# A change to a kernel

A Trainium2 kernel in Tile. Each change is traced through the code before it is run; then its result is given, and at the end why.

## The inputs

From the reference program:

~~~python
D_MODEL = 1024
BATCH = 1
SEQ = 1024
DEPTH = 1
HEAD_DIM = 64
SSM_WIDTH = 3 * D_MODEL // 8
FFT_WIDTH = D_MODEL // 4
ATT_WIDTH = D_MODEL - SSM_WIDTH - FFT_WIDTH
SSM_GROUP = 16
SSM_GROUPS = SSM_WIDTH // SSM_GROUP
SSM_STATE = 64
FFT_HEADS = FFT_WIDTH // HEAD_DIM
N_Q_HEADS = ATT_WIDTH // HEAD_DIM
N_KV_HEADS = 2
GQA_GROUP = N_Q_HEADS // N_KV_HEADS
KV_WIDTH = N_KV_HEADS * HEAD_DIM
IN_WIDTH = SSM_WIDTH + FFT_WIDTH + ATT_WIDTH + 2 * KV_WIDTH
WINDOW = 128
BLOCK = 128
KV_SPAN = 3 * BLOCK
D_FF = ((8 * D_MODEL // 3 + 255) // 256) * 256
DT_MIN = 1e-3
DT_MAX = 1e-1
RMS_EPS = 1e-6
NEG_INF = -1e30
N_BRANCHES = 4
BRANCH_WIDTH = D_MODEL // N_BRANCHES
LRU_CONV = 4
LRU_BLOCKS = 8
LRU_BLOCK = BRANCH_WIDTH // LRU_BLOCKS
LRU_C = 8.0
POOL_WINDOWS = (2, 4, 8, 16)
POOL_GROUP = BRANCH_WIDTH // len(POOL_WINDOWS)
HGRN_HEADS = 4
HGRN_DK = BRANCH_WIDTH // HGRN_HEADS
HGRN_DV = BRANCH_WIDTH // HGRN_HEADS
HGRN_CHUNK = 64
SCONV_WIDTH = 3
D_FF_2 = 4 * D_MODEL
def setup_inputs(seed=0):
    out = dict(first_inputs(seed))
    for name, value in second_inputs(seed + 1).items():
        if name != "x":
            out[name + "_2"] = value
    return out
def setup_inputs(seed=0):
    import zlib
    import numpy as np
    out = dict(_drawn_inputs(seed))
    spreads = {}
    factors = {'lam_re': 200.0,
     'conv_b': 8.0,
     'lru_b_a_2': 64.0,
     'lru_b_x_2': 30.236,
     'hgrn_norm_2': 14.111,
     'lam_im': 64.0,
     'log_dt': 45.984,
     'b_re': 45.0,
     'b_im': 46.184,
     'c_re': 44.528,
     'c_im': 43.184,
     'lru_conv_b_2': 4.29,
     'pool_scale_2': 3.91}
    for name, (base, spread) in spreads.items():
        noise = np.random.default_rng([zlib.crc32(name.encode()), seed]).standard_normal(out[name].shape)
        drawn = base * np.exp(spread * noise) if base else spread * noise
        out[name] = jnp.asarray(drawn.astype(out[name].dtype))
    for name, factor in factors.items():
        out[name] = (out[name] * factor).astype(out[name].dtype)
    return out
~~~

## The kernel

This version passes the check below. Parts that the changes do not touch are left out, as marked.

~~~python
import math
from contextlib import ExitStack
import numpy as np
import concourse.bacc as bacc
import concourse.bass as bass
import concourse.tile as tile
from concourse import mybir
from concourse.bass_utils import run_bass_kernel_spmd
F32 = mybir.dt.float32
F32R = mybir.dt.float32r
I32 = mybir.dt.int32
BF16 = mybir.dt.bfloat16
AF = mybir.ActivationFunctionType
ALU = mybir.AluOpType
PSUM = bass.MemoryType.PSUM
DRAM = bass.MemoryType.DRAM
P = 128
T = 1024
H = 512
KT = 8
EPS = 1e-6
NG = 24
MAGIC = 12582912.0
# ... lines 24 to 31 left out
PC = {}
# ... lines 33 to 42 left out
NPC = _n
class K:
    pass
def drive(*streams):
    live = [[g, float(n), 0.0, None] for g, n in streams]
    while live:
# ... lines 49 to 51 left out
        try:
            c = next(s[0])
        except StopIteration:
            live.remove(s)
            continue
        if callable(c):
            s[3] = c
        else:
            s[2] += c
def finish(gen):
    drive((gen, 1.0))
class Tagged:
    def __init__(self, pool, bufs):
        self.pool, self.bufs = pool, bufs
    def tile(self, shape, dt, tag, name):
        return self.pool.tile(shape, dt, tag=tag, bufs=self.bufs[tag], name=name)
class Cut:
    def __init__(self, t):
        self.t, self.n = t, 0
    def tile(self, shape, dt, tag=None, name=None):
        o, self.n = self.n, self.n + shape[1]
        t = self.t[:, o:o + shape[1]]
        return t if dt == F32 else t.bitcast(dt)
    def next(self, n):
        return lambda: self.tile([P, n], F32)
def rr(ap):
    return ap.bitcast(F32)
class Weights:
    AHEAD = 1
    def __init__(self, k, src, n, first=0):
        self.k, self.src, self.n = k, src, n
        self.loaded = self.pos = first
        self.parts = {}
    def _prep(self, i, room=None):
        nc, pool = self.k.nc, self.k.wp
        r = pool.tile([P, KT, P], F32, tag="raw", bufs=2, name=f"wraw{i}")
        nc.sync.dma_start(out=r, in_=self.src[i])
        if room:
            hi, lo = (room(F32R).rearrange("p (m c) -> p m c", c=P) for _ in range(2))
        else:
            hi = pool.tile([P, KT, P], F32R, tag="whi", bufs=3, name=f"whi{i}")
            lo = pool.tile([P, KT, P], F32R, tag="wlo", bufs=3, name=f"wlo{i}")
        nc.scalar.copy(hi, r)
        nc.vector.tensor_tensor(out=lo, in0=r, in1=rr(hi), op=ALU.subtract)
        self.parts[i] = (hi, lo)
    def next(self, n=1, room=None):
        while self.loaded < min(self.pos + n + self.AHEAD, self.n):
            self._prep(self.loaded, room if self.pos + 2 <= self.loaded < self.pos + n else None)
            self.loaded += 1
        out = [self.parts.pop(self.pos + j) for j in range(n)]
        self.pos += n
        return out if n > 1 else out[0]
def mm3(nc, ps, rhs, halves, first=True, last=True):
    cut = lambda h: h if isinstance(h, slice) else S2H[h]
    n = len(rhs)
    for i, (wh, wl, xh, xl) in enumerate(rhs):
        a, z = first and i == 0, last and i == n - 1
        for h in halves:
            nc.tensor.matmul(ps(h), lhsT=wh, rhs=xh[:, cut(h)], start=a, stop=False)
        for h in halves:
            nc.tensor.matmul(ps(h), lhsT=wh, rhs=xl[:, cut(h)], start=False, stop=False)
        for h in halves:
            nc.tensor.matmul(ps(h), lhsT=wl, rhs=xh[:, cut(h)], start=False, stop=z)
def lin(k, ps, wsub, act, halves=(0, 1)):
    hi, lo = wsub
    mm3(k.nc, ps,
        [(hi[:, i], lo[:, i], act[0][i], act[1][i]) for i in range(KT)], halves)
def new_act(k):
    hi = [k.ap.tile([P, T], F32R, tag=f"ah{i}", name=f"acth{i}") for i in range(KT)]
    lo = [k.ap.tile([P, T], F32R, tag=f"al{i}", name=f"actl{i}") for i in range(KT)]
    return hi, lo
def split(k, hi, lo, x):
    k.nc.scalar.copy(hi, x)
    k.nc.vector.tensor_tensor(out=lo, in0=x, in1=rr(hi), op=ALU.subtract)
def rsqrt(V, r, ms, t):
    M, Ad = ALU.mult, ALU.add
    V.tensor_scalar(out=r.bitcast(I32), in0=ms.bitcast(I32), scalar1=-0.5, scalar2=float(0x5F3759DF), op0=M, op1=Ad)
    for _ in range(3):
        newton(V, r, ms, t)
def newton(V, r, ms, t):
    M, Ad = ALU.mult, ALU.add
    V.scalar_tensor_tensor(out=t, in0=r, scalar=-0.5, in1=r, op0=M, op1=M)
    V.tensor_tensor(out=t, in0=t, in1=ms, op=M)
    V.scalar_tensor_tensor(out=r, in0=t, scalar=1.5, in1=r, op0=Ad, op1=M)
def row_rstd(k, srcs):
    nc, V = k.nc, k.nc.vector
    n = len(srcs)
    st = k.sm.tile([P, 4, 2], F32, tag="st", bufs=4, name="st")
    ss, ms, r, t = (st[:, j, 0:n] for j in range(4))
    for j, s in enumerate(srcs):
        nc.scalar.activation(k.bd["junk"](), s, AF.Square, accum_out=ss[:, j:j + 1])
    nc.scalar.activation(t, ss, AF.Sqrt, scale=1.0 / T, bias=k.eps)
    V.tensor_scalar(out=ms, in0=ss, scalar1=1.0 / T, scalar2=EPS, op0=ALU.mult, op1=ALU.add)
    V.reciprocal(out=r, in_=t)
    newton(V, r, ms, t)
    return r
def post_pair(k, ys, xs, gg, dst):
    nc, V = k.nc, k.nc.vector
    r = row_rstd(k, ys)
    for j, y in enumerate(ys):
        V.scalar_tensor_tensor(out=y, in0=y, scalar=r[:, j:j + 1], in1=gg, op0=ALU.mult, op1=ALU.mult)
        V.tensor_tensor(out=y, in0=y, in1=xs[j], op=ALU.add)
        nc.sync.dma_start(out=dst[j], in_=y)
def scaled_T(k, ys, ps_of):
    nc = k.nc
    r = row_rstd(k, ys)
    dg = []
    for j in range(2):
        dg.append(k.bd["dg"]())
        nc.scalar.mul(dg[j], k.ident, r[:, j:j + 1])
    for q in range(2):
        ps = ps_of()
        for i in range(4):
            kt = 4 * q + i
            for j in range(2):
                nc.tensor.matmul(ps[:, i, j * P:(j + 1) * P], lhsT=ys[j][:, kt * P:(kt + 1) * P], rhs=dg[j], start=True, stop=True)
        for i in range(4):
            yield 4 * q + i, ps[:, i]
def pre_pair(k, ys, pr, A, sh, act):
    nc, V = k.nc, k.nc.vector
    o = slice(pr * 256, pr * 256 + 256)
    for kt, ps in scaled_T(k, ys, lambda: k.pmm.tile([P, 4, 256], F32, tag="pmm", name="ps_tr")):
        hi, lo = act[0][kt][:, o], act[1][kt][:, o]
        a = A[:, kt:kt + 1]
        if sh is None:
            nc.scalar.activation(hi, ps, AF.Copy, scale=a)
            V.scalar_tensor_tensor(out=lo, in0=ps, scalar=a, in1=rr(hi), op0=ALU.mult, op1=ALU.subtract)
        else:
            u = k.bd["u"]()
            nc.scalar.activation(u, ps, AF.Identity, scale=a, bias=sh[:, kt:kt + 1])
            split(k, hi, lo, u)
class Boundary:
    def __init__(self, k, src, dst, gg, A, sh, act):
        self.k, self.src, self.dst, self.gg_row, self.A, self.sh, self.act = k, src, dst, gg, A, sh, act
        self.xs = {}
    def load(self, tt):
        if tt < 8:
            self.xs[tt] = self.k.bd["xl"]()
            self.k.nc.sync.dma_start(out=self.xs[tt], in_=self.src[tt])
    def start(self):
        self.gg = self.k.bd["gg"]()
        self.k.nc.sync.dma_start(out=self.gg, in_=self.gg_row)
        self.load(0)
        self.load(1)
    def row(self, Y, tt):
# ... lines 197 to 199 left out
        elif tt % 2:
            t = (tt - 1, tt)
        else:
            return
        ys = [Y[i] for i in t]
        post_pair(k, ys, [self.xs[i] for i in t], self.gg, [self.dst[i] for i in t])
        for i in t:
            self.load(i + 2)
        if self.act is not None:
            pre_pair(k, ys, tt // 2, self.A, self.sh, self.act)
def rows(k, parts, lhs, tt, ps, start=True, stop=True):
    nc = k.nc
    o = slice(tt * P, (tt + 1) * P)
    n = len(parts)
    for i in range(n):
        a, z = start and i == 0, stop and i == n - 1
        wh, wl = (a_.rearrange("p m c -> p (m c)") for a_ in parts[i])
        xh, xl = (a_[:, o] for a_ in lhs[i])
        for c in range(2):
            nc.tensor.matmul(ps[c], lhsT=xh, rhs=wh[:, S2H[c]], start=a, stop=False)
        for c in range(2):
            nc.tensor.matmul(ps[c], lhsT=xh, rhs=wl[:, S2H[c]], start=False, stop=False)
        for c in range(2):
            nc.tensor.matmul(ps[c], lhsT=xl, rhs=wh[:, S2H[c]], start=False, stop=z)
def rows_sum(k, ps, y, first):
    for c in range(2):
        o = y[:, S2H[c]]
        if first:
            k.nc.scalar.copy(o, ps[c])
        else:
            k.nc.vector.tensor_tensor(out=o, in0=o, in1=ps[c], op=ALU.add)
def row_halves(k):
    return [k.psm.tile([P, H], F32, tag="psm", name="ps_row") for _ in range(2)]
def row_pair(k):
    p = k.pmm.tile([P, T], F32, tag="pmm", name="ps_rows")
    return [p[:, S2H[c]] for c in range(2)]
def rows_group(k, w, lhs, Y, first, bnd=None, n_early=0):
    n = len(lhs)
    parts = w.next(n, k.bd["spare"] if n > 2 else None)
    if bnd is not None:
        bnd.start()
    early = {}
    for tt in range(n_early):
        early[tt] = (row_halves if tt < 2 else row_pair)(k)
        rows(k, parts[:2], lhs[:2], tt, early[tt], stop=False)
    for tt in range(8):
        if tt in early:
            ps = early[tt]
            rows(k, parts[2:], lhs[2:], tt, ps, start=False)
        else:
            ps = row_halves(k)
            rows(k, parts, lhs, tt, ps)
        rows_sum(k, ps, Y[tt], first)
        if bnd is not None:
            bnd.row(Y, tt)
def halves(k, w, act, n=2):
    ws = w.next(n)
    ps = [[k.psm.tile([P, H], F32, tag="psm", name="ps_half") for _ in range(2)] for _ in range(n)]
    for o, h in ((slice(0, 512), 0), (slice(512, 768), 1), (slice(768, 1024), 1)):
        for t in range(n):
            lin(k, lambda _: ps[t][h][:, o.start - h * H:o.stop - h * H], ws[t], act, (o,))
    return ps
def ffn(k, w, n_groups, up, bnd):
    Y = [k.t4.tile([P, T], F32, tag="y4", bufs=KT, name=f"y{m}") for m in range(8)]
    pend = None
    for G in range(n_groups):
        g = [tuple(k.t4.tile([P, T], F32R, tag="g4", bufs=8, name=n) for n in ("ghi", "glo")) for _ in range(2)]
        up(G, g)
        if pend is not None and G < n_groups - 1:
            rows_group(k, w, pend, Y, G == 1)
            pend = None
        pend = (pend or []) + g
    rows_group(k, w, pend, Y, False, bnd, 3)
def ffn1(k, w, act, bnd):
# ... lines 274 to 288 left out
    def up(G, g):
        for j in range(2):
            f = 2 * G + j
            cg, cv = (k.t4.tile([P, T], F32, tag="c4", bufs=4, name=n) for n in ("cg", "cv"))
            if f == 0:
                pg, pv = halves(k, w, act)
            else:
                pg, pv = ([k.pmm.tile([P, T], F32, tag="pmm", name=n)] for n in ("ps_g", "ps_v"))
# ... lines 297 to 304 left out
def ffn2(k, w, act, bnd):
    nc, V = k.nc, k.nc.vector
    def up(G, g):
        first = halves(k, w, act) if G == 0 else None
        for j in range(2):
            r = k.t4.tile([P, T], F32, tag="c4", bufs=4, name="rl")
            if G == 0:
                ps = first[j]
            else:
                ps = [k.pmm.tile([P, T], F32, tag="pmm", name="ps_u")]
# ... lines 315 to 321 left out
def gemv1(k, i, r):
    nc = k.nc
    nc.sync.dma_start(out=r, in_=k.A["wa"][i])
    nc.vector.tensor_tensor_reduce(out=r, in0=r, in1=k.crow, scale=1.0, scalar=0.0, op0=ALU.mult, op1=ALU.add,
                                   accum_out=k.mod[:, i:i + 1])
def mod_rest(k, room):
    V = k.nc.vector
    for i in range(16, 48):
        gemv1(k, i, room(i))
        yield 1.0
    V.tensor_tensor(out=k.mod[:, 16:48], in0=k.mod[:, 16:48], in1=k.pcall("b_ada")[:, 16:48], op=ALU.add)
    V.tensor_tensor(out=k.cols[:, 8:16], in0=modcol(k, 2), in1=k.pcall("g_post_mix"), op=ALU.mult)
    V.scalar_tensor_tensor(out=k.cols[:, 16:24], in0=modcol(k, 4), scalar=1.0, in1=k.pcall("g_pre_ffn"), op0=ALU.add, op1=ALU.mult)
    V.tensor_tensor(out=k.cols[:, 24:32], in0=modcol(k, 5), in1=k.pcall("g_post_ffn"), op=ALU.mult)
    for j, o in ((0, 8), (1, 24)):
        k.nc.sync.dma_start(out=k.rows[j:j + 1].rearrange("a (m p) -> p (a m)", p=P), in_=k.cols[:, o:o + 8])
def modcol(k, i):
    return k.mod[:, 8 * i:8 * i + 8]
def small_exp(k, pool, x, shape, tag, minus_one=False):
    nc, V = k.nc, k.nc.vector
    mk = lambda n: pool.tile(shape, F32, tag=f"{tag}_{n}", name=f"{tag}_{n}")
    n, f, p, e = mk("n"), mk("f"), mk("p"), mk("e")
    ei = pool.tile(shape, I32, tag=f"{tag}_i", name=f"{tag}_i")
# ... lines 345 to 367 left out
NS = 48
def s5_tables(k, sp, tmp):
    nc, V = k.nc, k.nc.vector
    s = sp.tile([P, 3, NS], F32, name="s5s")
    nc.sync.dma_start(out=s, in_=k.A["s5s"].rearrange("p a g d -> p a (g d)"))
    lr, li, ld = s[:, 0], s[:, 1], s[:, 2]
    mk = lambda n, shape=(P, NS): sp.tile(list(shape), F32, name="s5_" + n)
# ... lines 375 to 381 left out
    def reduce(o, n):
        V.tensor_scalar(out=n, in0=o, scalar1=INV2PI, scalar2=MAGIC, op0=M, op1=Ad)
        V.tensor_scalar(out=n, in0=n, scalar1=MAGIC, scalar2=None, op0=Su)
        for c in (C2PI_1, C2PI_2, C2PI_3):
            V.scalar_tensor_tensor(out=o, in0=n, scalar=-c, in1=o, op0=M, op1=Ad)
        V.tensor_scalar(out=o, in0=o, scalar1=3.1415925, scalar2=-3.1415925, op0=ALU.min, op1=ALU.max)
# ... lines 388 to 402 left out
    are, aim = mk("are"), mk("aim")
# ... lines 404 to 408 left out
    u0, u1 = (tmp.tile([P, 8, NS], F32, tag="t2", name=f"s5_u{j}") for j in (0, 1))
    def cmul(ore, oim, a, b, t0, t1):
        tt(t0, a[0], b[0], M)
        tt(t1, a[1], b[1], M)
        tt(ore, t0, t1, Su)
        tt(t0, a[0], b[1], M)
        tt(t1, a[1], b[0], M)
        tt(oim, t0, t1, Ad)
# ... lines 417 to 439 left out
    q = [sp.tile([P, NS, 8], F32, name=f"s5_q{c}") for c in (0, 1)]
# ... lines 441 to 451 left out
    e = [sp.tile([P, NS, 8], F32, name=f"s5_e{c}") for c in (0, 1)]
# ... lines 453 to 455 left out
        pr, pi = (v(pw[:, c], d)[:, :, es] for c in (0, 1))
# ... lines 457 to 460 left out
    return dict(q=q, e=e, r8=r8, w8=w8)
def s5(k, sp, tb, U):
    nc, V = k.nc, k.nc.vector
    M, Ad, Su = ALU.mult, ALU.add, ALU.subtract
    t2 = lambda n: k.t2.tile([P, 512], F32, tag="t2", name="s5" + n)
    ps_ = lambda n, shape=(P, 512): k.ps5.tile(list(shape), F32, tag="psm", name="ps_" + n)
    zs = sp.tile([P, 352], F32, name="c_z")
    nc.sync.dma_start(out=zs, in_=k.A["c_z"])
    jm = sp.tile([P, P], F32, name="c_j")
    nc.sync.dma_start(out=jm, in_=k.A["c_j"])
    kio = sp.tile([P, P], F32, name="c_k")
    nc.sync.dma_start(out=kio, in_=k.A["c_k"])
    def inputs(s, c):
        c.kt = sp.tile([P, 2, 8, 16], F32, tag="kt", bufs=1, name="kt")
        c.cts, c.wvs = [], []
        dd = sp.tile([16, 8, 16], F32, tag="dd", bufs=1, name="dd")
        V.tensor_tensor(out=dd, in0=k.ident[0:16, 0:16].unsqueeze(1).to_broadcast([16, 8, 16]),
                        in1=k.pcall("dskip")[0:16, 8 * s:8 * s + 8].unsqueeze(2).to_broadcast([16, 8, 16]), op=M)
        for b in range(4):
            g0 = 8 * s + 2 * b
            bb = sp.tile([P, 2, 4, 16], F32, tag="bb", bufs=2, name="bb")
            nc.sync.dma_start(out=bb, in_=k.A["s5b"][g0 // 2])
            ct = sp.tile([P, 3, 2, 16], F32, tag="ct", bufs=5, name="ct")
# ... lines 484 to 504 left out
    def within(c):
        c.tm = k.tm([P, 8, 8, 16])
        for hf in range(2):
            tp = ps_("t", (P, 4, P))
            for ii in range(4):
                i = 4 * hf + ii
                for d, off in ((0, 112 + 16 * (7 - i)), (1, 112 - 16 * i)):
                    nc.tensor.matmul(tp[:, ii], lhsT=zs[:, off:off + P], rhs=c.kt[:, d].rearrange("p g c -> p (g c)"),
                                     start=d == 0, stop=d == 1)
            for ii in range(4):
                nc.scalar.copy(c.tm[:, :, 4 * hf + ii], tp[:, ii].rearrange("p (g c) -> p g c", c=16))
            yield 1.0
    def begin(s, c, b, q):
# ... lines 518 to 522 left out
        L3 = sp.tile([P, 4, 192], F32, tag="l3", bufs=2, name="l3")
# ... lines 524 to 548 left out
    def scan(q):
        q.y = t2("y")
        x, y = q.x, q.y
        V.tensor_tensor(out=x, in0=q.cs, in1=q.vp, op=M)
        V.tensor_tensor(out=y, in0=q.sn, in1=q.jp, op=M)
        V.tensor_tensor(out=x, in0=x, in1=y, op=Su)
        for n in range(4):
            o = slice(n * P, (n + 1) * P)
            rv = tb["r8"][:, q.n0 + n:q.n0 + n + 1].to_broadcast([P, P])
            ya, xa = (y[:, o], x[:, o]) if n % 2 == 0 else (y[:, o][:, ::-1], x[:, o][:, ::-1])
            V.tensor_tensor_scan(out=ya, data0=rv, data1=xa, initial=0.0, op0=M, op1=Ad)
        yield 1.0
# ... lines 561 to 594 left out
def fourier(k, fp, y):
    nc, V = k.nc, k.nc.vector
    M, Ad, Su = ALU.mult, ALU.add, ALU.subtract
    ps_ = lambda n, shape=(P, 512): k.pat.tile(list(shape), F32, tag="sc", name="ps_" + n)
# ... lines 599 to 611 left out
    ps = ps_("cw", (P, 2, 2, P))
# ... lines 613 to 630 left out
    AB = [k.scr(0, c).rearrange("p (t e) -> p t e", t=4) for c in range(2)]
# ... lines 632 to 651 left out
        mp = ps_("m", (P, 1))
        for tt in range(4):
            nc.tensor.matmul(mp, lhsT=AB[0][:, tt, t * P:(t + 1) * P], rhs=k.altc, start=tt == 0, stop=False)
        nc.tensor.matmul(mp, lhsT=a5[:, t * P:(t + 1) * P], rhs=alt[:, 0:1], start=False, stop=True)
# ... lines 656 to 661 left out
def attention(k, sp, q, kt, vt):
# ... lines 663 to 667 left out
    nsink = sp.tile([P, 6], F32, name="nsink")
    V.tensor_scalar(out=nsink, in0=sink, scalar1=-1.0, scalar2=None, op0=ALU.mult)
    room = [(5, 0), (5, 1), (6, 0), (6, 1), (0, 0), (0, 1)]
    def begin(n, c):
        c.k0, c.k1 = max(n - 1, 0), min(n + 2, 8)
        c.n, c.nk = n, (c.k1 - c.k0) * P
        sm = sp.tile([P, 4, 6], F32, tag="asm", bufs=3, name="asm")
        c.nm, c.es, c.den, c.rd = (sm[:, j] for j in range(4))
        c.ss = [k.scr(*room[3 * (n % 2) + t])[:, 0:768].rearrange("p (w s) -> p w s", w=2) for t in range(3)]
    def score(c, h):
        t, w = divmod(h, 2)
        n, nk, s = c.n, c.nk, c.ss[t]
        b0 = (c.k0 - n + 1) * P
        o = slice(64 * w, 64 * w + 64)
        ps = k.psm.tile([P, 384], F32, tag="psm", name="ps_s")
        nc.tensor.matmul(ps[:, :nk], lhsT=q[t][o, n * P:(n + 1) * P], rhs=kt[o, c.k0 * P:c.k1 * P], start=True, stop=True)
        V.tensor_tensor_reduce(out=s[:, w, :nk], in0=ps[:, :nk], in1=bias[t][:, w, b0:b0 + nk], scale=1.0,
                               scalar=nsink[:, h:h + 1], op0=ALU.add, op1=ALU.min, accum_out=c.nm[:, h:h + 1])
    def exp(c, h):
        s = c.ss[h // 2][:, h % 2, :c.nk]
        nc.scalar.activation(s, s, AF.Exp, scale=-1.0, bias=c.nm[:, h:h + 1], accum_out=c.den[:, h:h + 1])
        if h == 5:
            V.tensor_tensor(out=c.es, in0=sink, in1=c.nm, op=ALU.add)
            nc.scalar.activation(c.es, c.es, AF.Exp)
    def turn(c, h):
        t, w = divmod(h, 2)
        tp = k.pat.tile([P, 384], F32, tag="sc", name="ps_pt")
        pt = sp.tile([P, 384], F32, tag="pt", bufs=2, name="pt")
        for b in range(c.k1 - c.k0):
            nc.tensor.transpose(tp[:, b * P:(b + 1) * P], c.ss[t][:, w, b * P:(b + 1) * P], k.ident)
        nc.scalar.copy(pt[:, :c.nk], tp[:, :c.nk])
        return pt
    def weigh(c, h, pt):
        nb = c.k1 - c.k0
        w = h % 2
        for b in range(nb):
            nc.tensor.matmul(c.op[:, h], lhsT=pt[:, b * P:(b + 1) * P], rhs=vt[:, c.k0 + b, 64 * w:64 * w + 64], start=b == 0, stop=b == nb - 1)
    def end(c):
        n = c.n
        V.tensor_tensor(out=c.den, in0=c.den, in1=c.es, op=ALU.add)
        V.reciprocal(out=c.rd, in_=c.den)
        os = sp.tile([P, 384], F32, tag="os", bufs=1, name="os")
        V.tensor_tensor(out=os.rearrange("p (h v) -> p h v", h=6), in0=c.op, in1=c.rd.unsqueeze(2).to_broadcast([P, 6, 64]), op=ALU.mult)
        tp = k.pat.tile([P, 3, P], F32, tag="sc", name="ps_ot")
        for t in range(3):
            nc.tensor.transpose(tp[:, t], os[:, t * P:(t + 1) * P], k.ident)
        for t in range(3):
            nc.scalar.copy(q[t][:, n * P:(n + 1) * P], tp[:, t])
# ... lines 716 to 721 left out
    for n in range(8):
# ... lines 723 to 727 left out
        c.op = k.pat.tile([P, 6, 64], F32, tag="o", name="ps_o")
# ... lines 729 to 743 left out
def to_chunks(k, uj, u):
    d = k.dp.tile([8, P, P], F32, tag="uj", bufs=3, name="uj_d")
    k.nc.sync.dma_start(out=d.rearrange("j p k -> p j k"), in_=uj)
    k.nc.sync.dma_start(out=u.rearrange("p g k -> p (g k)"), in_=d.rearrange("j (c g) k -> (j c) (g k)", c=16))
def s5_out(k, U, y):
    nc, V = k.nc, k.nc.vector
    wg = [k.t2.tile([P, 3, P], F32, tag="t2", name="wglu") for _ in range(3)]
    for i in range(3):
        nc.sync.dma_start(out=wg[i], in_=k.A["wglu"][:, i])
    for s in range(3):
        d = k.dp.tile([8, P, P], F32, tag=f"uy{s}", name=f"uy{s}")
        nc.sync.dma_start(out=d.rearrange("j (c g) k -> (j c) (g k)", c=16), in_=U[s].rearrange("p g k -> p (g k)"))
        nc.sync.dma_start(out=U[s], in_=d.rearrange("j p k -> p j k"))
    for m in range(3):
        hi, lo = y(m)
        for h in range(2):
            j = slice(4 * h, 4 * h + 4)
            ps = k.psm.tile([P, 4, P], F32, tag="psm", name="ps_glu")
            for i in range(3):
                nc.tensor.matmul(ps, lhsT=wg[i][:, m], rhs=U[i][:, j], start=i == 0, stop=i == 2)
            sg, o = (k.t2.tile([P, 4, P], F32, tag="t2", name=n) for n in ("sg", "so"))
# ... lines 765 to 768 left out
def start(k, w, act, xp, room):
    nc, V = k.nc, k.nc.vector
    k.bd = dict(junk=lambda: xp.tile([P, T], BF16, name="junk"))
    xs = []
    for tt in range(8):
        x = xp.tile([P, T], F32, name=f"x{tt}")
        nc.sync.dma_start(out=x, in_=k.A["x"][tt])
        xs.append(x)
    nc.sync.dma_start(out=k.crow, in_=k.A["cb"])
    ws = w.next(2)
    for pr in range(4):
        r = row_rstd(k, xs[2 * pr:2 * pr + 2])
        for j in range(2):
            x = xs[2 * pr + j]
            V.tensor_scalar(out=x, in0=x, scalar1=r[:, j:j + 1], scalar2=None, op0=ALU.mult)
    ps = [k.pmm.tile([P, T], F32, tag="pmm", name="ps_z") for _ in range(2)]
    A = k.cols[:, 0:8]
    for kt in range(KT):
        for i in (kt, 8 + kt):
            gemv1(k, i, room())
            V.tensor_tensor(out=k.mod[:, i:i + 1], in0=k.mod[:, i:i + 1], in1=k.pc("b_ada", i), op=ALU.add)
        V.scalar_tensor_tensor(out=A[:, kt:kt + 1], in0=k.mod[:, 8 + kt:9 + kt], scalar=1.0, in1=k.pc("g_pre_mix", kt),
                               op0=ALU.add, op1=ALU.mult)
        for h in range(2):
            pt = k.psm.tile([P, 4, P], F32, tag="psm", name="ps_x")
            for j in range(4):
                nc.tensor.transpose(pt[:, j], xs[4 * h + j][:, kt * P:(kt + 1) * P], k.ident)
            u = xp.tile([P, H], F32, tag="u", bufs=4, name="u")
            nc.scalar.activation(u, pt.rearrange("p a b -> p (a b)"), AF.Identity, scale=A[:, kt:kt + 1], bias=k.mod[:, kt:kt + 1])
            split(k, act[0][kt][:, S2H[h]], act[1][kt][:, S2H[h]], u)
        for t in range(2):
            mm3(nc, lambda h: ps[t][:, S2H[h]], [(ws[t][0][:, kt], ws[t][1][:, kt], act[0][kt], act[1][kt])], (0, 1),
                first=kt == 0, last=kt == KT - 1)
    return ps
def block1_mixer(k, w, boundary):
    nc, tc = k.nc, k.tc
    def tp(n, c, bufs=1, **kw):
        return c.enter_context(tc.tile_pool(name=n, bufs=bufs, reuse_waits="tile", **kw))
    with ExitStack() as c0:
        k.psm = k.ps5 = tp("psm", c0, 4, space=PSUM)
        c_mm, c_left, c_u = ExitStack(), ExitStack(), ExitStack()
        k.pmm = tp("pmm", c_mm, 2, space=PSUM)
        act = new_act(k)
        spa = tp("s5a", c_left)
        k.crow = spa.tile([P, T], F32, name="crow")
        c_wa = ExitStack()
        wa = tp("wa", c_wa)
        room = lambda: wa.tile([P, T], F32, tag="wa", bufs=4, name="wa")
        with ExitStack() as c1:
            first = start(k, w, act, tp("stx", c1), room)
        k.t4 = Tagged(tp("t4", c0, side="right"), dict(t4=8))
        up = tp("s5u", c_u, side="right")
        k.t2 = tp("t2", c_u, 14, side="right")
        U = [up.tile([P, KT, P], F32, name=f"U{s}") for s in range(3)]
        z = []
        def w_in(i):
            if i < 2:
                ps = first[i]
            else:
                ps = k.pmm.tile([P, T], F32, tag="pmm", name="ps_z")
                lin(k, lambda h: ps[:, S2H[h]], w.next(), act)
            t = k.t4.tile([P, T], F32, tag="t4", name=f"z{i}")
            if i < 3:
# ... lines 832 to 834 left out
            elif 5 <= i < 8:
                nc.scalar.mul(t, ps, -0.125)
            else:
                nc.scalar.copy(t, ps)
            z.append(t)
        for i in range(3):
            w_in(i)
        k.tm = lambda s: spa.tile(s, F32, tag="tm", bufs=1, name="tm")
# ... lines 843 to 846 left out
        def y(i):
            if i not in names:
                names[i] = tuple(k.ap.tile([P, T], F32R, tag=t % i, name="act") for t in ("ah%d", "al%d"))
            return names[i]
        def main():
# ... lines 852 to 854 left out
            vt = k.t4.tile([P, KT, P], F32, tag="t4", name="vt")
            for hf in range(2):
                ps = k.pmm.tile([P, 4, P], F32, tag="pmm", name="ps_vt")
                for b in range(4):
                    nc.tensor.transpose(ps[:, b], z[9][:, (4 * hf + b) * P:(4 * hf + b + 1) * P], k.ident)
                nc.scalar.copy(vt[:, 4 * hf:4 * hf + 4], ps)
            c_mm.close()
            k.pat = Tagged(tp("pat", c_mm, space=PSUM), dict(sc=3, o=1))
            k.scr = lambda i, j: k.ap.tile([P, T], F32, tag=("ah%d", "al%d")[j] % i, name="scr")
            yield from fourier(k, z[3:5], y)
            ready.append(1)
            yield from attention(k, sp, z[5:8], z[8], vt)
            c_mm.close()
            k.pmm = tp("pmm_b", c_mm, 2, space=PSUM)
            for t in range(2):
                split(k, *y(5 + t), z[5 + t])
            Y.extend(k.t4.tile([P, T], F32, tag="t4", name=f"y{tt}") for tt in range(8))
            for n in range(2):
                parts, lhs = w.next(2), [y(i) for i in W_OUT_ORDER[2 * n:2 * n + 2]]
                for tt in range(8):
                    ps = row_pair(k)
# ... lines 876 to 878 left out
        def rest():
            yield lambda: ready
            yield from mod_rest(k, lambda i: k.scr(*((7, 0), (7, 1), (1, 1), (1, 0))[i % 2]))
        Y, ready = [], []
        drive((main(), 200.0), (s5(k, sp, tb, U), 160.0), (rest(), 50.0))
        c_left.close()
        out = tp("s5y", c0)
        for i in (7, 0, 1, 2):
            names[i] = tuple(out.tile([P, T], F32R, name=f"s5y{i}{n}") for n in "hl")
        split(k, *y(7), z[7])
        s5_out(k, U, y)
        c_u.close()
        rows_group(k, w, [y(i) for i in W_OUT_ORDER[4:]], Y, False, boundary(tp("bnd", c0)))
        c_mm.close()
def block_diag(k, j):
    t = k.mp.tile([P, 2, P], F32, tag="bd", bufs=2, name=f"bd{j}")
    k.nc.sync.dma_start(out=t, in_=k.A["bd"][:, j])
    return t
def short_conv(k, z):
# ... lines 898 to 900 left out
    for i in range(2):
        t = k.t4.tile([P, T], F32, tag="bt", name="sc_c")
# ... lines 903 to 908 left out
    for i in range(2):
        y = k.t4.tile([P, T], F32, tag="ys", name="sc_y")
# ... lines 911 to 917 left out
def pooling(k, z):
# ... lines 919 to 921 left out
    pinv = k.mp.tile([P, 2, 16], F32, name="pinv")
    nc.sync.dma_start(out=pinv, in_=k.A["c_pinv"])
    out, ds = [], []
    def last():
        for x, d, i in zip(out, ds, (0, 1)):
            for h in (0, 1):
                ps = k.psm.tile([P, H], F32, tag="psm", name="ps_pl")
                nc.tensor.matmul(ps, lhsT=wb[:, i], rhs=d[:, S2H[h]], start=True, stop=True)
                nc.scalar.activation(x[:, S2H[h]], ps, AF.Copy, scale=k.pc("psc", i))
    for i in range(2):
        x = k.t4.tile([P, T], F32, tag="ys", name="pl_x")
        nc.scalar.copy(x, z())
        bufs = [k.t4.tile([P, T], F32, tag="bt", name="pl_s") for _ in range(2)]
# ... lines 935 to 949 left out
def lru_tables(k):
    nc, V = k.nc, k.nc.vector
    M, Ad = ALU.mult, ALU.add
    mp = Cut(k.mp.tile([P, 20], F32, name="lt"))
    mk = lambda n: mp.tile([P, 2], F32)
# ... lines 955 to 971 left out
def lru(k, z, sp4):
# ... lines 973 to 976 left out
    for i in range(2):
        ps = z()
        xc = k.t4.tile([P, T], F32, tag="ys", name="lru_xc")
        nc.scalar.activation(xc, ps, AF.Identity, scale=k.pc("lcw3", i), bias=k.pc("lcb", i))
# ... lines 981 to 984 left out
    for i in range(2):
        t = k.t4.tile([P, T], F32, tag="ys", name="lru_gl")
# ... lines 987 to 989 left out
    for i in range(2):
        xc, g = out[i], []
        for w, b in ((wa, "lba"), (wx, "lbx")):
            t = k.t4.tile([P, T], F32, tag="bt", name="lru_g")
            for h in (0, 1):
                pg = k.psm.tile([P, H], F32, tag="psm", name="ps_lru")
# ... lines 996 to 1001 left out
        w = k.t4.tile([P, T], F32, tag="bt", name="lru_w")
# ... lines 1003 to 1013 left out
def hgrn_bounds(k):
    nc, V = k.nc, k.nc.vector
    mp = Cut(k.mp.tile([P, 10], F32, name="hb"))
    mk = lambda n: mp.tile([P, 2], F32)
# ... lines 1018 to 1028 left out
def hgrn_qk(k, z, first):
# ... lines 1030 to 1032 left out
    mk = lambda n, tag="m4": k.t4.tile([P, T], F32, tag=tag, name="h_" + n)
# ... lines 1034 to 1053 left out
def hgrn_vg(k, z, vt, g):
    nc, V = k.nc, k.nc.vector
    mk = lambda n, tag: k.t4.tile([P, T], F32, tag=tag, name="h_" + n)
    for i in range(2):
        t, v = mk("i", "bt"), k.t4.tile([P, KT, P], F32, tag="m4", name="h_vt")
        nc.scalar.copy(t, z())
        for hf in range(2):
            ps = k.psm.tile([P, 4, P], F32, tag="psm", name="ps_hv")
# ... lines 1062 to 1067 left out
        ps = z()
# ... lines 1069 to 1073 left out
def hgrn(k, q, kk, b, vt, g):
    nc, V = k.nc, k.nc.vector
    M, Ad, Su = ALU.mult, ALU.add, ALU.subtract
    mask = k.mp.tile([P, 7, 64], F32, name="hmask")
    nc.sync.dma_start(out=mask, in_=k.A["c_mask"])
    mi = mask.bitcast(I32)
    t2 = lambda n: k.t2.tile([P, H], F32, tag="t2", name="h" + n)
    sb = [k.mp.tile([P, 2, 64], F32, name=f"hst{j}") for j in range(2)]
# ... lines 1082 to 1084 left out
    qb = [k.t2.tile([P, 4, 2, 64], F32, tag="qb", name="h_qb") for _ in range(2)]
# ... lines 1086 to 1088 left out
    for i in range(2):
        for hf in range(2):
            o = S2H[hf]
            qs, ks, bs = q[i][:, o], kk[i][:, o], b[i][:, o]
            ST = k.t2.tile([P, 2, 4, P], F32, tag="st4", name="h_st")
            for e in range(2):
                r = slice(64 * e, 64 * e + 64)
                ps = k.psm.tile([P, 4, P], F32, tag="psm", name="ps_hd")
# ... lines 1097 to 1101 left out
            for l in range(7):
                w = 64 >> l
                E = t2("E")
# ... lines 1105 to 1117 left out
                ps = k.psm.tile([P, 4, 2, 64], F32, tag="psm", name="ps_hl")
# ... lines 1119 to 1129 left out
            dk = k.mp.tile([P, 4], F32, tag="hdk", bufs=2, name="hdk")
# ... lines 1131 to 1134 left out
            ps = k.psm.tile([P, 4, P], F32, tag="psm", name="ps_hk")
# ... lines 1136 to 1142 left out
            po = k.psm.tile([P, 4, 2, 64], F32, tag="psm", name="ps_ho")
            for c in range(4):
# ... lines 1145 to 1150 left out
                if n < 7:
                    pst = k.psm.tile([P, 2, 64], F32, tag="psm", name="ps_hs")
# ... lines 1153 to 1164 left out
            sm = k.mp.tile([P, 3, 8], F32, tag="hsm", bufs=2, name="hsm")
# ... lines 1166 to 1173 left out
            ps = k.psm.tile([P, 4, P], F32, tag="psm", name="ps_ht")
# ... lines 1175 to 1178 left out
def mixer2(k, w, act, boundary):
    nc, V, tc = k.nc, k.nc.vector, k.tc
    c0 = ExitStack()
    tp = lambda n, c=c0, bufs=1, **kw: c.enter_context(tc.tile_pool(name=n, bufs=bufs, reuse_waits="tile", **kw))
    k.pmm = tp("pmm2", bufs=2, space=PSUM)
    k.psm = tp("psm2", bufs=4, space=PSUM)
    k.t4 = Tagged(tp("m2t4"), dict(m4=8, ys=6, bt=3, sg=4))
    k.mp = tp("m2s")
    def z():
        ps = k.pmm.tile([P, T], F32, tag="pmm", name="ps_z2")
        lin(k, lambda h: ps[:, S2H[h]], w.next(), act)
        return ps
    def gate():
        sg = k.t4.tile([P, T], F32, tag="sg", name="sgate")
        nc.scalar.activation(sg, z(), AF.Sigmoid)
        return sg
    def gates():
        out = []
        for _ in range(4):
            out.append(gate())
            yield 10.4
        return out
    def parts(tag, x):
        hi, lo = (k.t4.tile([P, T], F32R, tag=tag, name=n) for n in ("phi", "plo"))
        split(k, hi, lo, x)
        return hi, lo
    ys, merged = {}, [None] * KT
    def weigh(br, q, sgs, y):
        wh, wl = w.next()
        for j in range(4):
            m, sg = 4 * q + j, sgs[j]
            if merged[m] is None:
                merged[m] = dst = k.t4.tile([P, T], F32, tag="m4", name=f"merged{m}")
            else:
                dst = sg
            for h in (0, 1):
                ps = k.psm.tile([P, H], F32, tag="psm", name="ps_bo")
# ... lines 1216 to 1220 left out
    with ExitStack() as ch:
        k.t2 = Tagged(tp("m2h", ch), dict(t2=5, st4=1, qb=2))
        qkb = hgrn_qk(k, z, first)
        vt, ys[2] = [], []
        sp4 = lru_tables(k)
        got = {}
        def main():
            yield from hgrn_vg(k, z, vt, ys[2])
            ys[3] = yield from short_conv(k, z)
            ys[1], last = yield from pooling(k, z)
            sgs = []
            for j in range(4):
                sgs.append(gate())
                yield 10.4
                if j == 1:
                    last()
            got["sgs"] = sgs
        drive((main(), 167.0), (hgrn(k, *qkb, vt, ys[2]), 50.0))
    k.by = tp("m2y")
    def branch(br, sgs=None):
        y = []
        for i in range(2):
            hi, lo = (k.by.tile([P, T], F32R, tag="by", bufs=4, name=n) for n in ("byh", "byl"))
            split(k, hi, lo, ys[br][i])
            y.append((hi, lo))
        for q in range(2):
            if sgs is None:
                sgs = yield from gates()
            weigh(br, q, sgs, y)
            yield 10.4
            sgs = None
    def lru_():
        ys[0] = yield from lru(k, z, sp4)
    finish(branch(3, got["sgs"]))
    l = lru_()
    for _ in range(4):
        next(l)
    drive((branch(1), 104.0), (l, 2.0))
    finish(branch(0))
    c = branch(2)
    for _ in range(5):
        next(c)
    lhs = [parts("bt" if m == 3 else "ys", merged[m]) for m in range(4)]
    finish(c)
    for m in range(4, KT):
        if m < 6:
            hi, lo = (k.by.tile([P, T], F32R, tag="by", bufs=4, name=n) for n in ("phi", "plo"))
            split(k, hi, lo, merged[m])
            lhs.append((hi, lo))
        else:
            lhs.append(parts("sg", merged[m]))
    Y = [k.t4.tile([P, T], F32, tag="m4", name=f"y{tt}") for tt in range(8)]
    tile_ = lambda tag, n, dt=F32: k.t4.tile([P, T], dt, tag=tag, name=n)
    k.bd = dict(junk=lambda: k.mp.tile([P, T], BF16, name="junk"), dg=Cut(tile_("bt", "dg")).next(P), xl=lambda: tile_("ys", "xl"), gg=lambda: tile_("bt", "gg"),
                spare=lambda dt: tile_("ys", "spare", dt))
    rows_group(k, w, lhs[0:2], Y, True)
    rows_group(k, w, lhs[2:4], Y, False)
    rows_group(k, w, lhs[4:], Y, False, boundary())
    c0.close()
def ffn_order(n_groups, ups, down):
    out = []
    for G in range(n_groups):
        for f in (2 * G, 2 * G + 1):
            out += [("col",) + u(f) for u in ups]
        if G:
            out += [("row", down, 2 * G - 2), ("row", down, 2 * G - 1)]
    return out + [("row", down, 2 * n_groups - 2), ("row", down, 2 * n_groups - 1)]
BRANCHES = [3, 1, 0, 2]
W_OUT_ORDER = [3, 4, 5, 6, 7, 0, 1, 2]
# ... lines 1290 to 1293 left out
    slots = {0: [4, 3, 5, 6, 8, 9, 7, 2], 1: [0, 1]}
# ... lines 1295 to 1302 left out
N_SUB = len(weight_order())
def pack_weights(d):
    out = np.empty((N_SUB, P, KT, P), np.float32)
    for n, (kind, a, b) in enumerate(weight_order()):
        if kind == "col":
            out[n] = d[a][:, b * P:(b + 1) * P].reshape(KT, P, P).transpose(1, 0, 2)
        elif kind == "row":
            out[n] = d[a][b * P:(b + 1) * P].reshape(P, KT, P)
        else:
            w = d["w_branch_2"][a][:, b * H:(b + 1) * H]
            out[n] = w.reshape(2, P, 4, P).transpose(1, 2, 0, 3).reshape(P, KT, P)
    return out
def cols(v):
    v = np.asarray(v, np.float32).reshape(-1)
    return v.reshape(-1, P).T
Q_HEADS = [0, 3, 1, 4, 2, 5]
U_COLS = np.arange(384).reshape(3, 8, 16).transpose(0, 2, 1).reshape(-1)
def pack(i):
# ... lines 1321 to 1335 left out
    def put(name, v):
        o, n = PC[name]
        pc[:, o:o + n] = v
# ... lines 1339 to 1350 left out
    put("hnorm", np.tile(f["hgrn_norm_2"][0], 2)[:, None])
    put("sink", np.broadcast_to(f["sink"][0][Q_HEADS], (P, 6)))
    put("dskip", np.tile(f["d_skip"][0].reshape(NG, 16).T, (8, 1)))
    a["pcol"] = pc
    def dup(v):
        return np.tile(v[0].transpose(2, 1, 0), (2, 1, 1))
# ... lines 1357 to 1361 left out
    cr, ci = (np.tile(f[n][0].transpose(2, 0, 1), (2, 1, 1)) for n in ("c_re", "c_im"))
    a["s5c"] = np.stack([cr, ci], 1).reshape(P, 2, 12, 2, 16).transpose(2, 0, 1, 3, 4)
    a["wglu"] = f["w_glu"][0][U_COLS][:, U_COLS].reshape(3, P, 3, P).transpose(1, 0, 2, 3)
    def blocks(v, n):
        m = P // n
        out = np.zeros((P, v.shape[0] // m, P), np.float32)
        for j in range(v.shape[0]):
            o = (j % m) * n
            out[o:o + n, j // m, o:o + n] = v[j]
        return out
    a["bd"] = np.stack([blocks(f["w_fft"][0], 64), blocks(f["pool_w_2"][0], 64),
                        blocks(f["lru_w_a_2"][0], 32), blocks(f["lru_w_x_2"][0], 32)], 1)
    a.update(constants())
# ... lines 1375 to 1416 left out
def setup(ctx, tc, A):
# ... lines 1418 to 1420 left out
    tp = lambda n, **kw: ctx.enter_context(tc.tile_pool(name=n, bufs=1, **kw))
    cp, k.sm = tp("const"), tp("small")
    k.wp, k.ap, k.dp = tp("wp"), tp("actp"), tp("dram", space=DRAM)
    pcol = cp.tile([P, NPC], F32, name="pcol")
    nc.sync.dma_start(out=pcol, in_=A["pcol"])
    k.pcall = lambda n: pcol[:, PC[n][0]:PC[n][0] + PC[n][1]]
    k.pc = lambda n, i: pcol[:, PC[n][0] + i:PC[n][0] + i + 1]
    k.ident = cp.tile([P, P], F32, name="ident")
    nc.sync.dma_start(out=k.ident, in_=A["c_id"])
    ccol = cp.tile([P, 4], F32, name="ccol")
    nc.sync.dma_start(out=ccol, in_=A["c_col"])
    k.sgn, k.altc, k.pwin = ccol[:, 0:1], ccol[:, 1:2], ccol[:, 2:4]
    k.hpi = cp.tile([P, 1], F32, name="hpi")
    nc.vector.memset(k.hpi, math.pi / 2)
    k.eps = cp.tile([P, 1], F32, name="eps")
    nc.vector.memset(k.eps, EPS)
    k.one = cp.tile([P, 1], F32, name="one")
    nc.vector.memset(k.one, 1.0)
    k.mod = cp.tile([P, 48], F32, name="mod")
    k.cols = cp.tile([P, 32], F32, name="cols")
    return k
def ffn_phase(k, fn, w, act, boundary):
    with ExitStack() as c:
        tp = lambda n, bufs=1, **kw: c.enter_context(k.tc.tile_pool(name=n, bufs=bufs, reuse_waits="tile", **kw))
        k.pmm = tp("pmmf", bufs=2, space=PSUM)
        k.psm = tp("psmf", bufs=4, space=PSUM)
        k.t4 = tp("f4")
        bp = tp("fb")
        k.bd = bound_tiles(bp)
        k.bd["spare"] = lambda dt: k.t4.tile([P, T], dt, tag="c4", bufs=4, name="spare")
        fn(k, w, act, boundary)
def bound_tiles(p, xl=3):
    return dict(junk=lambda: p.tile([P, T], BF16, name="junk"),
                dg=lambda: p.tile([P, P], F32, tag="dg", bufs=4, name="dg"),
                xl=lambda: p.tile([P, T], F32, tag="xl", bufs=xl, name="xl"),
                gg=lambda: p.tile([P, T], F32, name="gg"),
                u=lambda: p.tile([P, 256], F32, tag="u", bufs=2, name="u"),
                spare=lambda dt: p.tile([P, T], dt, tag="spare", bufs=4, name="spare"))
class Later:
    def __init__(self, k, *a, last=False):
        self.k, self.a, self.last, self.act = k, a, last, None
    def start(self):
        self.act = None if self.last else new_act(self.k)
        self.b = Boundary(self.k, *self.a, self.act)
        self.b.start()
    def row(self, Y, tt):
        self.b.row(Y, tt)
def build(tc, A, out):
    with ExitStack() as ctx:
        k = setup(ctx, tc, A)
        w = Weights(k, A["W"], N_SUB)
        x = [A["x"]] + [k.dp.tile([8, P, T], F32, name=f"xr{j}") for j in range(3)] + [out]
        k.rows = k.dp.tile([2, T], F32, name="rows")
        row = lambda j: k.rows[j:j + 1].to_broadcast([P, T])
        b = [Later(k, x[0], x[1], row(0), k.cols[:, 16:24], modcol(k, 3)),
             Later(k, x[1], x[2], row(1), k.pcall("n_mix_pre"), None),
             Later(k, x[2], x[3], A["gr"][0], k.pcall("n_mlp_pre"), None),
             Later(k, x[3], x[4], A["gr"][1], None, None, last=True)]
        def first(pool):
            k.bd = bound_tiles(pool, 2)
            return b[0]
        block1_mixer(k, w, first)
        ffn_phase(k, ffn1, w, b[0].act, b[1])
        mixer2(k, w, b[1].act, lambda: b[2])
        ffn_phase(k, ffn2, w, b[2].act, b[3])
def kernel(**inputs):
    arrays = pack(inputs)
    nc = bacc.Bacc("TRN2", target_bir_lowering=False, num_devices=1)
    A = {n: nc.dram_tensor("in_" + n, a.shape, F32, kind="ExternalInput").ap() for n, a in arrays.items()}
    out = nc.dram_tensor("out", (8, P, T), F32, kind="ExternalOutput").ap()
    with tile.TileContext(nc) as tc:
        build(tc, A, out)
    r = run_bass_kernel_spmd(nc, [{"in_" + n: a for n, a in arrays.items()}], core_ids=[0])
    return np.ascontiguousarray(r.results[0]["out"].reshape(1, T, KT * P))
~~~

## The check

Each version is built for the chip and then run in the instruction-level simulator with its race detector on. The run must end, and the outputs must be finite and agree with the reference within bounds. A version can fail by a data race, a semaphore race, a deadlock, NaN or inf, wrong values, a read of memory that it has not written, or a refusal by the build. The simulator fills memory that was never written with NaN and refuses most reads of bytes that still belong to an earlier tile. Tile gives a tile its slot at its first write; tiles of one tag take their slots in the order in which the code first writes them, while other ready work may be reordered; a deadlock over slots is found when the kernel is built. The race detector takes semaphore waits and drains, with what follows from them, as order. Queue order serves between TensorE's matmuls and transposes, except in the row-tile case below; on another engine it does not order a compute instruction's write after an earlier compute instruction's read, whatever the distance. It also counts as data races, when nothing orders them, two engines on one PSUM bank and 32-partition quadrant, reads included; two matmuls from different row tiles of one tiling mode into one bank and quadrant; and two Pool instructions in which different Q7 cores both read or both write the same 16 partitions, the cores being counted from each operand's start partition. A wait on an engine's compute instruction covers its earlier compute instructions. Most reads of SBUF or PSUM bytes last written under another tensor's name are refused, padding included.

## Change 1, to the kernel above

~~~diff
--- before.py
+++ after.py
@@ -152,25 +152,34 @@
         V.scalar_tensor_tensor(out=y, in0=y, scalar=r[:, j:j + 1], in1=gg, op0=ALU.mult, op1=ALU.mult)
         V.tensor_tensor(out=y, in0=y, in1=xs[j], op=ALU.add)
         nc.sync.dma_start(out=dst[j], in_=y)
-def scaled_T(k, ys, ps_of):
+def scaled_T(k, ys, pr, ps_of):
     nc = k.nc
     r = row_rstd(k, ys)
-    dg = []
+    late = pr >= k.bd["late"]
+    sc = []
     for j in range(2):
-        dg.append(k.bd["dg"]())
-        nc.scalar.mul(dg[j], k.ident, r[:, j:j + 1])
+        if late:
+            sc.append(k.bd["dg"]())
+            nc.scalar.mul(sc[j], k.ident, r[:, j:j + 1])
+        else:
+            sc.append(k.bd["z"]())
+            nc.scalar.mul(sc[j], ys[j], r[:, j:j + 1])
     for q in range(2):
         ps = ps_of()
         for i in range(4):
             kt = 4 * q + i
             for j in range(2):
-                nc.tensor.matmul(ps[:, i, j * P:(j + 1) * P], lhsT=ys[j][:, kt * P:(kt + 1) * P], rhs=dg[j], start=True, stop=True)
+                o = ps[:, i, j * P:(j + 1) * P]
+                if late:
+                    nc.tensor.matmul(o, lhsT=ys[j][:, kt * P:(kt + 1) * P], rhs=sc[j], start=True, stop=True)
+                else:
+                    nc.tensor.transpose(o, sc[j][:, kt * P:(kt + 1) * P], k.ident)
         for i in range(4):
             yield 4 * q + i, ps[:, i]
 def pre_pair(k, ys, pr, A, sh, act):
     nc, V = k.nc, k.nc.vector
     o = slice(pr * 256, pr * 256 + 256)
-    for kt, ps in scaled_T(k, ys, lambda: k.pmm.tile([P, 4, 256], F32, tag="pmm", name="ps_tr")):
+    for kt, ps in scaled_T(k, ys, pr, lambda: k.pmm.tile([P, 4, 256], F32, tag="pmm", name="ps_tr")):
         hi, lo = act[0][kt][:, o], act[1][kt][:, o]
         a = A[:, kt:kt + 1]
         if sh is None:
@@ -1271,7 +1280,7 @@
             lhs.append(parts("sg", merged[m]))
     Y = [k.t4.tile([P, T], F32, tag="m4", name=f"y{tt}") for tt in range(8)]
     tile_ = lambda tag, n, dt=F32: k.t4.tile([P, T], dt, tag=tag, name=n)
-    k.bd = dict(junk=lambda: k.mp.tile([P, T], BF16, name="junk"), dg=Cut(tile_("bt", "dg")).next(P), xl=lambda: tile_("ys", "xl"), gg=lambda: tile_("bt", "gg"),
+    k.bd = dict(junk=lambda: k.mp.tile([P, T], BF16, name="junk"), late=2, z=lambda: tile_("bt", "z"), dg=Cut(tile_("bt", "dg")).next(P), xl=lambda: tile_("ys", "xl"), gg=lambda: tile_("bt", "gg"),
                 spare=lambda dt: tile_("ys", "spare", dt))
     rows_group(k, w, lhs[0:2], Y, True)
     rows_group(k, w, lhs[2:4], Y, False)
@@ -1449,8 +1458,9 @@
         k.bd = bound_tiles(bp)
         k.bd["spare"] = lambda dt: k.t4.tile([P, T], dt, tag="c4", bufs=4, name="spare")
         fn(k, w, act, boundary)
-def bound_tiles(p, xl=3):
+def bound_tiles(p, xl=3, z=2, late=2):
     return dict(junk=lambda: p.tile([P, T], BF16, name="junk"),
+                late=late, z=lambda: p.tile([P, T], F32, tag="z", bufs=z, name="z"),
                 dg=lambda: p.tile([P, P], F32, tag="dg", bufs=4, name="dg"),
                 xl=lambda: p.tile([P, T], F32, tag="xl", bufs=xl, name="xl"),
                 gg=lambda: p.tile([P, T], F32, name="gg"),
@@ -1477,7 +1487,7 @@
              Later(k, x[2], x[3], A["gr"][0], k.pcall("n_mlp_pre"), None),
              Later(k, x[3], x[4], A["gr"][1], None, None, last=True)]
         def first(pool):
-            k.bd = bound_tiles(pool, 2)
+            k.bd = bound_tiles(pool, 2, 1, 2)
             return b[0]
         block1_mixer(k, w, first)
         ffn_phase(k, ffn1, w, b[0].act, b[1])
~~~

### Trace

1. The hunks, in order.
 - `scaled_T` gains `pr`. For `pr < k.bd["late"]` it scales each whole row tile into a new tile `z` ([P, 1024] fp32, 4096 bytes per partition) on ScalarE, and the PE does `transpose(o, sc[j][...], k.ident)`. For later pairs it keeps the diagonal matmul. PSUM tag `pmm` is unchanged.
 - `pre_pair` passes `pr`.
 - In `mixer2`, `k.bd` gets `late=2` and `z` from tag `bt` (3 slots), beside `dg` and `gg` of that tag.
 - `bound_tiles` gets `z` (default 2 slots) and `late` (default 2).
 - `first` in `build` calls `bound_tiles(pool, 2, 1, 2)`: `xl` 2 slots, `z` 1 slot, `late` 2.

2. Values. The old product is `ys[j]` block transposed times diag(r), so column t is scaled by r[t]. The new one scales row t of `ys[j]` by `r[:, j:j+1]`, then transposes against `k.ident`. Both give y[t, d]·r[t] at (d, t). `ys` is still intact, as `z` is a separate tile. The transpose output is fp32 [128, 128] and so are input and identity, as in `start`. Values close.

3. Legality. `nc.scalar.mul(sc[j], ys[j], r[:, j:j + 1])` is ScalarE, SBUF to SBUF, with a [P, 1] scale, the same form as the scale applied to `k.ident`. The transposes write bytes 0 to 4095 of a two-bank `pmm` tile in 512-byte pieces, none across a 2 KiB bank. `k.ident` is written by the DMA in `setup`. This closes.

4. Does `mixer2` have room in `bt` (3 slots)? `dg=Cut(tile_("bt", "dg"))` is a tile() call only; its slot comes at its first write, now in pair 2. `gg` is first written by `bnd.start()` in the last `rows_group`. By then the `bt` parts of `merged[3]` are read only by the group `lhs[2:4]`, which ends without any boundary work. So `gg` takes one slot and pair 0's two `z` take the other two once those matmuls end. Pair 1's two `z` follow pair 0's transposes. In pair 2 `dg` takes a slot freed by pair 1. The cuts run 0, 128, 256, 384, inside 1024 columns. No tile is held while waiting on its own successor here.

5. Does the `ffn1` phase fit? In bytes per partition: `wp` 2·4096 + 3·4096 + 3·4096 = 32768; `actp` 16·4096 = 65536; `f4` is y4 32768 + g4 32768 + c4 16384 = 81920; `fb` is junk 2048 + dg 2048 + xl 12288 + gg 4096 = 20480, plus the new z 8192. Sum 208896. The Trainium skill puts usable SBUF at about 208 KiB, so about 3900 remain. Printed constants: ident 512, mod 192, cols 128, a few padded columns about 128, `st` about 128; together near 1088. That leaves about 2800 bytes for `pcol`, or about 700 columns. `NPC` is left out, as are lines 274 to 288 of `ffn1`; the total cannot be completed. The printed column names suggest a few hundred columns, so a refusal is possible but not shown. `u` is not taken there, since `b[1]` has `sh` None, and `ffn2`'s boundary has no `act`, so takes neither `z` nor `dg`.

6. `ffn1`'s two `z` slots: pair 0 takes both, and pair 1's first `z` waits for the transposes of pair 0's first. Those wait for ScalarE's writes of `z` and for `pmm` slots freed by readers that come earlier. No cycle.

7. Block 1's boundary: one `z` slot. Pair 0, `late` = (0 >= 2) = False. Trip j = 0: `sc.append(k.bd["z"]())`, then `nc.scalar.mul(sc[0], ys[0], ...)` takes the only slot. Trip j = 1: a second tile of tag `z`, and `nc.scalar.mul(sc[1], ...)` is its first write. It needs the slot that `sc[0]` holds until its last reader.

8. Who reads `sc[0]`? In the code's order the PE does (kt 0, j 0), (kt 0, j 1), (kt 1, j 0), (kt 1, j 1), up to (kt 7, j 1). The last reader of `sc[0]` is (kt 7, j 0), after seven transposes that read `sc[1]`. In code order the chain is: `sc[1]`'s write waits for (kt 7, j 0); that stands behind (kt 0, j 1); that waits for `sc[1]`'s write. A cycle.

9. Can reordering break it? The j = 0 transposes depend on `sc[0]` alone, and `pmm_b` has two slots, so q = 0 and q = 1 could both hold PSUM tiles. If the eight j = 0 transposes were all hoisted, `sc[0]` would be released and the build could go on. Against that, `ps[:, i, j*P:(j+1)*P]` puts (i 0, j 0), (i 0, j 1), (i 1, j 0), (i 1, j 1) into one bank: 4·512 = 2048 bytes. Dependencies on PSUM are tracked by bank, and two TensorE instructions on one bank are kept in queue order. With that order (kt 1, j 0) may not precede (kt 0, j 1) and the hoist is barred. Then `sc[1]` never gets its slot.

10. Is that escape also blocked between q's? `ps` of q = 1 is another tile, so its j = 0 transpose of kt 4 could go early, but kt 1 to 3 in q = 0 already hold `sc[0]`. One barred reader is enough.

11. Does block 1 have the space for its bytes? `bnd`: junk 2048, z 4096, dg 2048, xl 8192, gg 4096, u 2048, spare 16384 = 38912, beside `wp` 32768, `actp` 65536, `t4` 32768, `s5y` 8 tiles 32768. Sum 202752, under the limit by about 10 KiB before constants. Space is not the first trouble here.

12. Races. `z` is written by ScalarE and read by the PE, with waits generated by Tile on each tile; a slot's reuse waits on the earlier readers. PSUM bank use, PE write then ScalarE or VectorE read, is as for the old matmuls. Nothing unordered is seen.

13. Weighing. The values and `mixer2`'s slots hold. The `ffn1` total is near the limit but unfinished. The fault met first is the single `z` slot for two tiles that are live together in block 1's boundary, with interleaved readers in one bank. The forecast is a slot deadlock found at the build; the remaining doubt is whether the scheduler is free to hoist the j = 0 transposes past the j = 1 ones.

Verdict before the run: it deadlocks (chance of passing: 23 in 100).

### Result

The version deadlocked.

~~~text
DeadlockException: Deadlock detected!
Tile z_3639 (needed by I-3640, InstActivation from kernel.py::166) is waiting for a slot of tag 'z' (without tag= or offset=, a tile's tag is its name) of pool 'bnd' (bufs=1); all of that tag's slots are held by z_3637.
Tile whi21_4330 (needed by I-4332, InstTensorCopy from kernel.py::94) is waiting for a slot of tag 'whi' of pool 'wp' (bufs=3); all of that tag's slots are held by whi18_3523, whi19_4146, whi20_4152.
Tile wraw23_4454 (needed by I-4455, InstDMACopy from kernel.py::88) is waiting for a slot of tag 'raw' of pool 'wp' (bufs=2); all of that tag's slots are held by wraw21_4328, wraw22_4382.
If the tiles on a line above must be live at the same time, raise bufs= for their tag or give some of them another tag.
  line 1501, in kernel: with tile.TileContext(nc) as tc:
~~~

## Trying a fix

Steps 7 to 9 found it: `z_3639` is `sc[1]`, `z_3637` is `sc[0]`, in pool `bnd` with `bufs=1`; the `whi21_4330` and `wraw23_4454` lines look like backlog behind it. Two live slots are needed; half-width tiles supply them in the same 4096 bytes.

~~~diff
--- before.py
+++ after.py
@@ -158,12 +158,13 @@
     late = pr >= k.bd["late"]
     sc = []
-    for j in range(2):
-        if late:
+    if late:
+        for j in range(2):
             sc.append(k.bd["dg"]())
             nc.scalar.mul(sc[j], k.ident, r[:, j:j + 1])
-        else:
-            sc.append(k.bd["z"]())
-            nc.scalar.mul(sc[j], ys[j], r[:, j:j + 1])
     for q in range(2):
+        if not late:
+            sc = [k.bd["z"]() for _ in range(2)]
+            for j in range(2):
+                nc.scalar.mul(sc[j], ys[j][:, q * H:(q + 1) * H], r[:, j:j + 1])
         ps = ps_of()
         for i in range(4):
@@ -174,5 +175,5 @@
                     nc.tensor.matmul(o, lhsT=ys[j][:, kt * P:(kt + 1) * P], rhs=sc[j], start=True, stop=True)
                 else:
-                    nc.tensor.transpose(o, sc[j][:, kt * P:(kt + 1) * P], k.ident)
+                    nc.tensor.transpose(o, sc[j][:, i * P:(i + 1) * P], k.ident)
         for i in range(4):
             yield 4 * q + i, ps[:, i]
@@ -1281,5 +1282,5 @@
     Y = [k.t4.tile([P, T], F32, tag="m4", name=f"y{tt}") for tt in range(8)]
     tile_ = lambda tag, n, dt=F32: k.t4.tile([P, T], dt, tag=tag, name=n)
-    k.bd = dict(junk=lambda: k.mp.tile([P, T], BF16, name="junk"), late=2, z=lambda: tile_("bt", "z"), dg=Cut(tile_("bt", "dg")).next(P), xl=lambda: tile_("ys", "xl"), gg=lambda: tile_("bt", "gg"),
+    k.bd = dict(junk=lambda: k.mp.tile([P, T], BF16, name="junk"), late=2, z=lambda: tile_("bt", "z")[:, 0:H], dg=Cut(tile_("bt", "dg")).next(P), xl=lambda: tile_("ys", "xl"), gg=lambda: tile_("bt", "gg"),
                 spare=lambda dt: tile_("ys", "spare", dt))
     rows_group(k, w, lhs[0:2], Y, True)
@@ -1461,5 +1462,5 @@
 def bound_tiles(p, xl=3, z=2, late=2):
     return dict(junk=lambda: p.tile([P, T], BF16, name="junk"),
-                late=late, z=lambda: p.tile([P, T], F32, tag="z", bufs=z, name="z"),
+                late=late, z=lambda: p.tile([P, H], F32, tag="z", bufs=z, name="z"),
                 dg=lambda: p.tile([P, P], F32, tag="dg", bufs=4, name="dg"),
                 xl=lambda: p.tile([P, T], F32, tag="xl", bufs=xl, name="xl"),
@@ -1488,5 +1489,5 @@
              Later(k, x[3], x[4], A["gr"][1], None, None, last=True)]
         def first(pool):
-            k.bd = bound_tiles(pool, 2, 1, 2)
+            k.bd = bound_tiles(pool, 2, 2, 2)
             return b[0]
         block1_mixer(k, w, first)
~~~

Both halves of a trip over `q` now have slots, and the next trip waits only for earlier transposes. Block 1 stays at the counted 202752 bytes per partition; the `ffn1` count falls from 208896 to 204800. In `mixer2`, `gg` and two `z` fill the three `bt` slots until `dg` follows. The remaining risk is a slot wait in `mixer2`, or left-out allocations that overrun the space; both look smaller than the chance of passing. Chance of passing: 80 in 100.

The patched version passed the check.

The run confirms that two half-width `z` slots let block 1's boundary finish; the patched version was not run on a chip. The patch cures the fault and keeps scaling plus transposes for pairs 0 and 1. Each `q` trip's `z` tiles wait for the previous trip's transposes, and each early pair takes four scalings. No run tested the `mixer2` and `ffn1` parts alone, and the pass proves neither byte total.

## Why change 1 failed

The rule is that two tiles live together need two slots, as each keeps its slot until its last reader. It comes from the code's interleaved readers and from the message's own advice to raise `bufs=`. Before the change, these lines were protected in block 1's boundary by the four slots of `dg`, of which each pair takes two.

On a chip. The build stops while the instructions are being ordered, so no program exists and nothing reaches a chip.

The trace in hindsight. The cause was reached rightly; steps 7 and 8 decided it. The doubt about hoisting the j = 0 transposes is settled as far as the build goes: it did not escape. Step 9's account of what bars the hoist is likely, but the message does not name it.

Step 10 is false where it takes "kt 1 to 3 in q = 0" as barred alike. By step 9's bank rule (kt 2, j 0) comes first in the second bank and is not barred by (kt 0, j 1); kt 1 and kt 3 are, each behind a j = 1 transpose in its own bank. One suffices.

Step 5's sum cannot be completed from the print, which leaves out `NPC` and lines 274 to 288; the patched version halves `z` in `ffn1`, so its pass alone does not settle the sum with two full-width tiles.

To carry over. When a change gives a helper tiles of a new tag, count the tiles of that tag, the first included, that must be written before the first one's last reader can run, in each caller's pool, against that caller's `bufs`.
